# Keeping the last quarter's normalised activations in SBUF for the gMLP layer's Strassen-style operand sums, moving the pool hand-over into that product, and dropping one pre-split output-weight block

A Trainium2 kernel in Tile, reviewed for correctness before it was run.

## The reference

~~~python
import jax, jax.numpy as jnp
from jax import lax
import numpy as np
D_MODEL = 1024
BATCH = 1
SEQ = 2048
DEPTH = 2
N_A_LAYERS = DEPTH // 2
N_B_LAYERS = DEPTH - N_A_LAYERS
EPS = 1e-6
CHUNK = 128
A_WIDTH = 2 * D_MODEL
A_GROUP_WIDTH = 256
A_GROUPS = A_WIDTH // A_GROUP_WIDTH
HEAD_DIM = 128
DILATED_GROUPS = ((128, 1), (512, 4), (2048, 16))
N_GROUPS = len(DILATED_GROUPS)
Q_HEADS_PER_GROUP = D_MODEL // HEAD_DIM
KV_HEADS_PER_GROUP = 2
Q_PER_KV = Q_HEADS_PER_GROUP // KV_HEADS_PER_GROUP
N_Q_HEADS = N_GROUPS * Q_HEADS_PER_GROUP
N_KV_HEADS = N_GROUPS * KV_HEADS_PER_GROUP
B_WIDTH = Q_HEADS_PER_GROUP * HEAD_DIM
BAND = 128
kernel_name = "yoco_gmlp_dilated_hybrid"
def rms_norm(x, g):
    xf = x.astype(jnp.float32)
    y = xf * lax.rsqrt(jnp.mean(xf * xf, axis=-1, keepdims=True) + EPS)
    return (y * g.astype(jnp.float32)).astype(x.dtype)
def ada_mod(c, w, b, n):
    h = jax.nn.silu(c) @ w + b
    return jnp.split(h[:, None, :], n, axis=-1)
def alibi_slopes():
    h = jnp.arange(1, N_Q_HEADS + 1, dtype=jnp.float32)
    return jnp.exp2(-8.0 * h / N_Q_HEADS)
def to_dilated(t, d):
    b, s = t.shape[:2]
    rest = t.shape[2:]
    span = d * BAND
    sp = -(-s // span) * span
    t = jnp.pad(t, [(0, 0), (0, sp - s)] + [(0, 0)] * len(rest))
    t = t.reshape((b, sp // d, d) + rest)
    t = jnp.swapaxes(t, 1, 2)
    return t.reshape((b, d, sp // span, BAND) + rest)
def from_dilated(t, s):
    b, d, nb = t.shape[:3]
    rest = t.shape[4:]
    t = t.reshape((b, d, nb * BAND) + rest)
    t = jnp.swapaxes(t, 1, 2)
    return t.reshape((b, nb * BAND * d) + rest)[:, :s]
def band_keys(t):
    prev = jnp.pad(t[:, :, :-1], [(0, 0), (0, 0), (1, 0)] + [(0, 0)] * 3)
    return jnp.concatenate([prev, t], axis=3)
def gmlp_layer(x, c, ada_w, ada_b, norm_g, w_in, sgu_g, w_s, b_s, w_out):
    bsz, s, _ = x.shape
    shift, scale, gate = ada_mod(c, ada_w, ada_b, 3)
    h = rms_norm(x, norm_g) * (1 + scale) + shift
    u, v, z = jnp.split(h @ w_in, 3, axis=-1)
    u = jax.nn.gelu(u)
    v = rms_norm(jax.nn.gelu(v), sgu_g)
    v = v.reshape(bsz, s // CHUNK, CHUNK, A_GROUPS, A_GROUP_WIDTH)
    w_causal = jnp.tril(w_s)
    mixed = jnp.einsum('gts,bcsge->bctge', w_causal, v) + b_s.T[None, None, :, :, None]
    y = u * mixed.reshape(bsz, s, A_WIDTH) * jax.nn.silu(z)
    return x + gate * (y @ w_out)
def shared_kv(x, c, ada_w, ada_b, norm_g, w_kv, k_norm_g):
    bsz, s, _ = x.shape
    shift, scale = ada_mod(c, ada_w, ada_b, 2)
    h = rms_norm(x, norm_g) * (1 + scale) + shift
    k, v = jnp.split(h @ w_kv, 2, axis=-1)
    k = rms_norm(k.reshape(bsz, s, N_KV_HEADS, HEAD_DIM), k_norm_g)
    v = v.reshape(bsz, s, N_KV_HEADS, HEAD_DIM)
    groups = []
    for g, (window, d) in enumerate(DILATED_GROUPS):
        hs = slice(g * KV_HEADS_PER_GROUP, (g + 1) * KV_HEADS_PER_GROUP)
        groups.append((band_keys(to_dilated(k[:, :, hs], d)),
                       band_keys(to_dilated(v[:, :, hs], d))))
    return groups
def dilated_group_attn(q, kb, vb, slopes, window, d):
    s = q.shape[1]
    ql = to_dilated(q, d)
    bsz, _, nb = ql.shape[:3]
    ql = ql.reshape(bsz, d, nb, BAND, KV_HEADS_PER_GROUP, Q_PER_KV, HEAD_DIM)
    sc = jnp.einsum('brnikgh,brnjkh->brnkgij', ql, kb, preferred_element_type=jnp.float32)
    i = jnp.arange(BAND)[:, None]
    j = jnp.arange(2 * BAND)[None, :]
    dq = BAND + i - j
    key_idx = (jnp.arange(nb)[:, None, None] - 1) * BAND + j
    valid = (dq >= 0) & (dq <= window // d) & (key_idx >= 0)
    bias = -slopes.astype(jnp.float32).reshape(KV_HEADS_PER_GROUP, Q_PER_KV)[:, :, None, None] \
        * (d * dq).astype(jnp.float32)
    sc = jnp.where(valid[:, None, None], sc + bias, -jnp.inf)
    m = jnp.max(sc, axis=-1, keepdims=True)
    p = jnp.exp(sc - m)
    l = jnp.sum(p, axis=-1, keepdims=True)
    o = jnp.einsum('brnkgij,brnjkh->brnikgh', p / l, vb.astype(jnp.float32))
    lse = jnp.moveaxis((m + jnp.log(l))[..., 0], -1, 3)
    o = from_dilated(o.reshape(bsz, d, nb, BAND, Q_HEADS_PER_GROUP, HEAD_DIM), s)
    lse = from_dilated(lse.reshape(bsz, d, nb, BAND, Q_HEADS_PER_GROUP), s)
    return o, lse
def dilated_layer(x, c, kv_groups, ada_w, ada_b, norm_g, w_in, q_norm_g, w_out):
    bsz, s, _ = x.shape
    shift, scale, gate = ada_mod(c, ada_w, ada_b, 3)
    h = rms_norm(x, norm_g) * (1 + scale) + shift
    qz = h @ w_in
    q = qz[..., :N_Q_HEADS * HEAD_DIM].reshape(bsz, s, N_Q_HEADS, HEAD_DIM)
    z = qz[..., N_Q_HEADS * HEAD_DIM:]
    q = rms_norm(q, q_norm_g) * (HEAD_DIM ** -0.5)
    slopes = alibi_slopes()
    outs, lses = [], []
    for g, (window, d) in enumerate(DILATED_GROUPS):
        hs = slice(g * Q_HEADS_PER_GROUP, (g + 1) * Q_HEADS_PER_GROUP)
        kb, vb = kv_groups[g]
        o, lse = dilated_group_attn(q[:, :, hs], kb, vb, slopes[hs], window, d)
        outs.append(o)
        lses.append(lse)
    alpha = jax.nn.softmax(jnp.stack(lses), axis=0)
    o = jnp.sum(alpha[..., None] * jnp.stack(outs), axis=0).astype(x.dtype)
    y = o.reshape(bsz, s, B_WIDTH) * jax.nn.silu(z)
    return x + gate * (y @ w_out)
def setup_inputs(seed: int = 0) -> dict:
    key = jax.random.key(seed)
    ks = jax.random.split(key, 24)
    nrm = lambda k, shape, sc: jax.random.normal(k, shape, jnp.float32) * sc
    D = D_MODEL
    return {
        "x": nrm(ks[0], (BATCH, SEQ, D), 1.0),
        "c": nrm(ks[1], (BATCH, D), 1.0),
        "a_ada_w": nrm(ks[2], (N_A_LAYERS, D, 3 * D), 0.5 * D ** -0.5),
        "a_ada_b": nrm(ks[3], (N_A_LAYERS, 3 * D), 0.01),
        "a_norm_g": 1.0 + nrm(ks[4], (N_A_LAYERS, D), 0.05),
        "a_w_in": nrm(ks[5], (N_A_LAYERS, D, 3 * A_WIDTH), D ** -0.5),
        "a_sgu_g": 1.0 + nrm(ks[6], (N_A_LAYERS, A_WIDTH), 0.05),
        "a_w_spatial": nrm(ks[7], (N_A_LAYERS, A_GROUPS, CHUNK, CHUNK), 0.5 * CHUNK ** -0.5),
        "a_b_spatial": 1.0 + nrm(ks[8], (N_A_LAYERS, A_GROUPS, CHUNK), 0.01),
        "a_w_out": nrm(ks[9], (N_A_LAYERS, A_WIDTH, D), A_WIDTH ** -0.5),
        "kv_ada_w": nrm(ks[10], (D, 2 * D), 0.5 * D ** -0.5),
        "kv_ada_b": nrm(ks[11], (2 * D,), 0.01),
        "kv_norm_g": 1.0 + nrm(ks[12], (D,), 0.05),
        "w_kv": nrm(ks[13], (D, 2 * N_KV_HEADS * HEAD_DIM), D ** -0.5),
        "k_norm_g": 1.0 + nrm(ks[14], (HEAD_DIM,), 0.05),
        "b_ada_w": nrm(ks[15], (N_B_LAYERS, D, 3 * D), 0.5 * D ** -0.5),
        "b_ada_b": nrm(ks[16], (N_B_LAYERS, 3 * D), 0.01),
        "b_norm_g": 1.0 + nrm(ks[17], (N_B_LAYERS, D), 0.05),
        "b_w_in": nrm(ks[18], (N_B_LAYERS, D, N_Q_HEADS * HEAD_DIM + B_WIDTH), D ** -0.5),
        "b_q_norm_g": 1.0 + nrm(ks[19], (N_B_LAYERS, HEAD_DIM), 0.05),
        "b_w_out": nrm(ks[20], (N_B_LAYERS, B_WIDTH, D), B_WIDTH ** -0.5),
    }
def reference(x, c, a_ada_w, a_ada_b, a_norm_g, a_w_in, a_sgu_g, a_w_spatial, a_b_spatial,
              a_w_out, kv_ada_w, kv_ada_b, kv_norm_g, w_kv, k_norm_g, b_ada_w, b_ada_b,
              b_norm_g, b_w_in, b_q_norm_g, b_w_out):
    kv_groups = None
    for layer in range(DEPTH):
        if layer < N_A_LAYERS:
            x = gmlp_layer(x, c, a_ada_w[layer], a_ada_b[layer], a_norm_g[layer], a_w_in[layer],
                           a_sgu_g[layer], a_w_spatial[layer], a_b_spatial[layer], a_w_out[layer])
        else:
            if layer == N_A_LAYERS:
                kv_groups = shared_kv(x, c, kv_ada_w, kv_ada_b, kv_norm_g, w_kv, k_norm_g)
            lb = layer - N_A_LAYERS
            x = dilated_layer(x, c, kv_groups, b_ada_w[lb], b_ada_b[lb], b_norm_g[lb], b_w_in[lb],
                              b_q_norm_g[lb], b_w_out[lb])
    return x
_drawn_inputs = setup_inputs
def setup_inputs(seed=0):
    import zlib
    import numpy as np
    out = dict(_drawn_inputs(seed))
    spreads = {}
    factors = {'a_ada_b': 8.0,
     'a_norm_g': 5.043,
     'a_sgu_g': 8.0,
     'a_b_spatial': 8.0,
     'kv_ada_b': 8.0,
     'kv_norm_g': 8.0,
     'k_norm_g': 8.0,
     'b_ada_b': 8.0,
     'b_norm_g': 8.0,
     'b_q_norm_g': 8.0}
    for name, (base, spread) in spreads.items():
        noise = np.random.default_rng([zlib.crc32(name.encode()), seed]).standard_normal(out[name].shape)
        drawn = base * np.exp(spread * noise) if base else spread * noise
        out[name] = __import__('jax').numpy.asarray(drawn.astype(out[name].dtype))
    for name, factor in factors.items():
        out[name] = (out[name] * factor).astype(out[name].dtype)
    return out
~~~

## The kernel before

This version passed the check below.

Parts that the change does not touch are left out, as marked.

~~~python
from contextlib import ExitStack, nullcontext
from itertools import chain
import numpy as np
import concourse.bacc as bacc
import concourse.bass as bass
import concourse.tile as tile
from concourse import mybir
from concourse.bass_utils import run_bass_kernel_spmd
from concourse.masks import make_identity
from concourse._compat import with_exitstack
F32 = mybir.dt.float32
F32R = mybir.dt.float32r
AF = mybir.ActivationFunctionType
ALU = mybir.AluOpType
AX = mybir.AxisListType
P = 128
D = 1024
S = 2048
AW = 2048
NQ = 4
TPQ = 4
QT = TPQ * P
NT = S // P
KT = D // P
EPS = 1e-6
NH = 24
DIL = (1, 4, 16)
BIG = 1.0e30
@with_exitstack
def trunk(ctx, tc, out, x, c, a_ada_w, a_ada_b, a_norm_g, a_w_in, a_sgu_g, a_w_spatial,
# ... lines 31 to 39 left out
    cp = ctx.enter_context(tc.tile_pool(name="cp", bufs=1))
    big = ctx.enter_context(tc.tile_pool(name="big", bufs=6))
    wp = ctx.enter_context(tc.tile_pool(name="wp", bufs=8))
    rp = ctx.enter_context(tc.tile_pool(name="rp", bufs=6))
    ep = ctx.enter_context(tc.tile_pool(name="ep", bufs=6))
    bp = ctx.enter_context(tc.tile_pool(name="bp", bufs=2))
    sp = ctx.enter_context(tc.tile_pool(name="sp", bufs=4))
    tp = ctx.enter_context(tc.tile_pool(name="tp", bufs=8))
    ps = ctx.enter_context(tc.tile_pool(name="ps", bufs=4, space=bass.MemoryType.PSUM))
    dp = ctx.enter_context(tc.tile_pool(name="dp", bufs=1, space=bass.MemoryType.DRAM))
    one = tc.alloc_tile_pool(name="one", bufs=1, side="right")
    cb = tc.alloc_tile_pool(name="cb", bufs=5)
    xp, ap_ = cb, None
    x1d = dp.tile([S, D], F32, name="x1d")
    kvd = dp.tile([S, 3, 512], F32, name="kvd")
    qd = [dp.tile([S, 2, 520], F32, name=f"qd{g}") for g in range(3)]
    od = [dp.tile([S, D], F32, name=f"od{g}") for g in range(3)]
    std = [dp.tile([S, 16], F32, name=f"std{g}") for g in range(3)]
    zd = dp.tile([S, D], F32, name="zd")
    gd = dp.tile([2, D], F32, name="gd")
    wod = dp.tile([2, KT, P, 2, 512], F32, name="wod")
    hd = dp.tile([2, P, KT, 256], F32, name="hd")
    hh = dp.tile([2, P, KT, QT], F32, name="hh")
    vh = dp.tile([2 * QT, AW], F32, name="vh")
    yd = [dp.tile([P, 2 * KT, QT], F32, name=f"yd{h}") for h in range(2)]
    wtd = dp.tile([2, 7, 4, P, 2, 512], F32, name="wtd")
    wt = [[dp.tile([512, 512], F32, name=f"wt{b}_{i}") for i in range(4)] for b in range(6)]
    fillers = []
    def fill(n):
        for _ in range(n):
            if not fillers:
                return
            g = fillers.pop(0)
# ... lines 73 to 77 left out
    rate = [0, 0]
    def tick(part=1.0):
        rate[1] += rate[0] * part
        n = int(rate[1])
        rate[1] -= n
# ... lines 83 to 91 left out
    def evt(name, dt=F32):
        return ep.tile([P, 512], dt, tag="ev", name=name)
    def pst(name, tag="a"):
        return ps.tile([P, 512], F32, tag=tag, name=name)
    ident = cp.tile([P, P], F32, name="ident")
    make_identity(nc, ident)
    ones = cp.tile([P, 1], F32, name="ones")
    nc.vector.memset(ones, 1.0)
    mhalf = cp.tile([P, 16], F32, name="mhalf")
    nc.vector.memset(mhalf, -0.5)
    def columns(rows, nm):
# ... lines 103 to 112 left out
        t = cp.tile([P, o], F32, name=f"cols{nm}")
        nc.vector.tensor_copy(t, pv[:, 0:o])
        return [t[:, i:i + r.shape[0] // P] for i, r in zip(off, rows)]
    def load_x(t):
        xt = xp.tile([P, D], F32, tag="xin", name=f"x_{t}")
# ... lines 118 to 121 left out
    sc = cp.tile([P, KT], F32, name="sc")
    xts += [load_x(1)]
    late = {}
    def late_constants():
# ... lines 126 to 129 left out
        gqk = cp.tile([P, 1], F32, name="gqk")
        nc.vector.tensor_scalar(gqk, kn, qn, float(P) ** -0.5, ALU.mult, ALU.mult)
        b_s = cp.tile([P, 8, P], F32, name="b_s")
# ... lines 133 to 135 left out
    dist = cp.tile([P, 256], F32, name="dist")
# ... lines 137 to 142 left out
    slopes = cp.tile([P, NH], F32, name="slopes")
    for h in range(NH):
        nc.gpsimd.memset(slopes[:, h:h + 1], 2.0 ** (-8.0 * (h + 1) / NH) * DIL[h // 8])
    upto = cp.tile([P, P], F32, name="upto")
# ... lines 147 to 149 left out
    def ada_acc(res, w, c0, nm, slots=None):
        acc = evt(f"acc_{nm}")
        def load(k):
            wt = xp.tile([P, 2, 512], F32, tag="xin", name=f"aw_{nm}{k}") if slots is None else slots[:, k // 2]
# ... lines 154 to 185 left out
    def ada_col(dst, w, c0, bo, nm):
        for h in range(2):
            res = []
            yield from ada_acc(res, w, c0 + h * 512, f"{nm}{h}")
            def sums(h=h, acc=res[0]):
                ks = slice(h * 4, h * 4 + 4)
                s4 = column_sums(acc, f"{nm}{h}")
# ... lines 193 to 198 left out
    def ada_gate(w, b, i, nm, slots=None):
        for h in range(2):
# ... lines 201 to 204 left out
            nc.sync.dma_start(row, b[:, 2 * D + h * 512:2 * D + (h + 1) * 512])
            def total(h=h, cs=cs, row=row, acc=res[0]):
                pg = pst(f"pg_{nm}{h}")
                nc.tensor.matmul(pg[0:1, :], ones, acc, start=True, stop=True)
# ... lines 209 to 211 left out
    def bcast(src, nm):
        t = bp.tile([P, 512], F32, tag="bc", name=nm)
        nc.sync.dma_start(t, src.broadcast_to([P, 512]))
        return t
    def rstd_of(ssq, n, width, nm):
        t = sp.tile([P, 16], F32, tag="rs", name=nm)
# ... lines 218 to 224 left out
    def wunits(w, k0, n0, nm, nk=KT, ordered=False):
        us = []
        for kk in range(nk):
            u = wp.tile([P, 2, 512], F32R, tag="w", name=f"w_{nm}{kk}")
            raw = rp.tile([P, 512], F32, tag="raw", name=f"raw_{nm}{kk}")
# ... lines 230 to 238 left out
    def store_late(n):
        for s in stores:
            s[0] += 1
        with tc.issue_after(last_ld[0].ins):
            while stores and stores[0][0] >= n:
                stores.pop(0)[1]()
    def mm3(pt, lh, ll, u, first, last, more=False):
        for a, w, f, e in ((lh, 0, first, False), (lh, 1, False, False), (ll, 0, False, last)):
            last_mm[0] = nc.tensor.matmul(pt, a, u[:, w, :], start=f, stop=e, skip_group_check=more)
    def dense(hs, w, n0, nm, evac, early=None, ready=None, begun=()):
        pts = {}
        for kh, (hh, hl) in enumerate(hs):
# ... lines 251 to 271 left out
    def dense_f(hh, hl, w, n0, nm, evac):
        pts = [pst(f"pd_{nm}_{i}", "d") for i in range(2)]
        for kk in range(0, KT, 4):
            for j in range(0, 4, 2):
                u = wp.tile([P, 2, 2, 256], F32R, tag="w", name=f"w_{nm}{kk + j}")
                raw = rp.tile([P, 2, 256], F32, tag="raw", name=f"raw_{nm}{kk + j}")
# ... lines 278 to 292 left out
    def combine_weights(blocks, where):
        todo = [(b, k) for b in blocks for k in range(4)]
        quads = {}
        def load(i):
# ... lines 297 to 299 left out
            for r in range(2):
# ... lines 301 to 305 left out
                else:
                    t = xp.tile([P, 2, 512], F32, tag="xin", name=f"cw{b}{k}{r}")
# ... lines 308 to 340 left out
    jobs, wo = [], {}
    def presplit(todo, tiles, ahead=1):
        us, raws = {}, {}
        for i in range(len(todo) + 1 + ahead):
            if i > ahead:
                nc.sync.dma_start(todo[i - ahead - 1][1], us.pop(i - ahead - 1).bitcast(F32))
            if i < len(todo):
                raws[i] = tiles(i, 0)
                with tc.issue_after(last_ld[0].ins):
                    nc.sync.dma_start(raws[i], todo[i][0])
            j = i - ahead
            if 0 <= j < len(todo):
                us[j] = tiles(j, 1)
                split(us[j][:, 0, :], us[j][:, 1, :], raws.pop(j))
# ... lines 355 to 357 left out
    def spare_tiles():
        t = one.tile([P, 8, 512], F32R, tag="big", name="pre")
        return lambda i, u: (t[:, 4 + 2 * (i % 2):6 + 2 * (i % 2), :] if u else t[:, i % 4, :].bitcast(F32))
    def own_tiles(nm):
        return lambda i, u: (wp.tile([P, 2, 512], F32R, tag="w", name=f"w{nm}s{i}") if u else
                             rp.tile([P, 512], F32, tag="raw", name=f"raw{nm}{i}"))
    def presplit_a():
        todo = [(a_w_out[(8 * h + 4 * r + k) * P:(8 * h + 4 * r + k + 1) * P, c * 512:(c + 1) * 512], wtd[h, 4 + r + c, k])
                for h in range(2) for r, c in ((0, 0), (1, 0), (1, 1)) for k in range(4)]
        return presplit(todo, own_tiles("a"))
    made = [False]
    def combine_out():
        def load(i):
            h, k = divmod(i, 4)
            q = []
            for r in range(2):
                t = cb.tile([P, 2, 512], F32, tag="xin", name=f"co{h}{k}{r}")
                nc.sync.dma_start(t, a_w_out[(8 * h + 4 * r + k) * P:(8 * h + 4 * r + k + 1) * P, :]
                                  .rearrange("p (c n) -> p c n", c=2))
                q += [t[:, c, :] for c in range(2)]
            return q
        nxt = load(0)
        yield
        yield
        for h in range(2):
            for k in range(4):
                t1, t3, t4, t2 = nxt
                if 4 * h + k < 7:
                    nxt = load(4 * h + k + 1)
                def keep(*todo):
                    us = []
                    for i, t in todo:
                        u = wp.tile([P, 2, 512], F32R, tag="w", name=f"cs{h}{k}{i}")
# ... lines 391 to 393 left out
                    for i, u in us:
                        nc.sync.dma_start(wtd[h, i, k], u.bitcast(F32))
                for o, a, b in ((t1, t3, t1), (t3, t2, t3), (t2, t2, t1), (t4, t4, t2)):
                    nc.vector.tensor_tensor(o, a, b, ALU.subtract)
                yield
                yield from keep((0, t1), (1, t2))
                yield from keep((2, t3), (3, t4))
        made[0] = True
    def y_parts(mt):
        return [{"11": m[:, 0:4, 0:256], "12": m[:, 4:8, 0:256],
                 "21": m[:, 0:4, 256:512], "22": m[:, 4:8, 256:512]} for m in mt]
    def y_op(Q, n):
        return big.tile([P, 2, 2, 4, 256], F32R, tag="big", name=f"yo{Q}{n}")
    def y_sums(f):
        nc.vector.tensor_tensor(f["21"], f["21"], f["22"], ALU.add)
        nc.vector.tensor_tensor(f["11"], f["21"], f["11"], ALU.subtract)
        nc.vector.tensor_tensor(f["12"], f["12"], f["11"], ALU.subtract)
    def o_weights(Q, w, h):
        if Q < 2 and w[0] != "t":
            return wunits(a_w_out, 8 * h + 4 * (w[0] == "2"), 512 * (w[1] == "2"), f"o{Q}{w}{h}_", 4)
        place = {"t1": 0, "t2": 1, "t3": 2, "t4": 3, "11": 4, "21": 5, "22": 6}
        us = []
        for k in range(4):
            u = wp.tile([P, 2, 512], F32R, tag="w", name=f"w_o{Q}{w}{h}_{k}")
            last_ld[0] = nc.sync.dma_start(u.bitcast(F32), wtd[h, place[w], k])
            us.append(u)
        return us
    def dense_o(Q, ops, fs, evac, loads, hook, after, begun=None):
        x, y = ([pst(f"pd_o{Q}{c}{i}", "d") for i in range(2)] for c in "ab")
        def weights(w, h):
            return o_weights(Q, w, h)
        nxt = [begun] if begun else []
        def product(pts, a, w, first, then, at=None, rows=()):
            for h in range(2):
                us = nxt.pop() if nxt else weights(w, h)
                if h:
                    store_late(0)
                    if then is after:
                        nxt.append(then())
                todo = [(k, i) for k in range(4) for i in range(2)]
                if h in rows:
                    todo.sort(key=lambda ki: ki[1])
# ... lines 436 to 479 left out
        w = [rp.tile([P, 512], F32, tag="raw", name=f"ow{Q}{i}") for i in range(2)]
# ... lines 481 to 491 left out
    def load_wo(n, q):
        if q % 2 == 0:
            wo[n, q // 2] = big.tile([P, 4, 2, 512], F32R, tag="big", name=f"wo{n}{q // 2}")
        h = q % 2 * 2
        nc.sync.dma_start(wo[n, q // 2][:, h:h + 2].bitcast(F32), wod[n, 2 * q:2 * q + 2].rearrange("k p t c -> p k t c"))
    def sum_tile(nm):
        return tp.tile([P, 520], F32, tag="st", name=f"st_{nm}")
    def dense_s(ops, b, nm, evac):
# ... lines 500 to 505 left out
        src.update({f"t{i + 1}": (wt[b][i], 0, 0) for i in range(4)})
        def product(pts, a, w, first):
            us = wunits(*src[w], f"{nm}{w}_", 4)
            store_late(5)
# ... lines 510 to 549 left out
    def dense_s2(ops, bs, nm, evac, late):
        x, y = ([pst(f"pd_{nm}{c}{i}", "d") for i in range(2)] for c in "ab")
        def weights(b, w):
            m_, n0 = block_of(b)
            src = {"11": (m_, 0, n0), "21": (m_, 4, n0), "22": (m_, 4, n0 + 512)}
            src.update({f"t{i + 1}": (wt[b][i], 0, 0) for i in range(4)})
            return wunits(*src[w], f"{nm}{b}{w}_", 4)
        def product(pts, a, b, w, first, us=None):
            us = us or weights(b, w)
            store_late(5)
# ... lines 560 to 575 left out
        def put(b, r, src, n):
            for i in range(2):
                evac(b, i + r, src[i], n)
        b0, b1 = bs
        product(x, "11", b0, "11", True)
        u = {b0: copy(x, "u0")}
        ready = weights(b0, "t4")
        late[0]()
        product(y, "22", b0, "t4", True, ready)
        w = {b0: copy(y, "w0")}
        ready = weights(b0, "21")
        late[1]()
        product(x, "12", b0, "21", False, ready)
        put(b0, 0, x, 0)
        ready = weights(b1, "11")
        late[2]()
        product(y, "11", b1, "11", True, ready)
        u[b1] = copy(y, "u1")
        product(x, "s2", b0, "t2", True)
        add(u[b0], x, u[b0])
        late[3]()
        product(y, "12", b1, "21", False)
        put(b1, 0, y, 0)
        late[4]()
        x, y = y, x
        for b in bs:
            if b == b1:
                product(x, "22", b, "t4", True)
                w[b] = copy(x, "w1")
                product(y, "s2", b, "t2", True)
                add(u[b], y, u[b])
            else:
                x, y = y, x
            product(x, "s3", b, "t3", True)
            v = tmp(f"v{b}")
            add(v, x, u[b])
            add(w[b], [t[:, 0:512] for t in v], w[b])
            put(b, 2, w[b], 0)
            product(y, "s1", b, "t1", True)
            add(v, y, v)
            put(b, 2, v, 1)
            add(u[b], y, u[b])
            product(x, "s4", b, "22", True)
            add(u[b], x, u[b])
            put(b, 0, u[b], 1)
            x, y = y, x
    def gate_raw(g, kind):
        nm = f"{'uz'[kind]}h{g}"
        raw = {}
        def load(n, pool, tag, src):
            raw[n] = pool.tile([P, 4, P], F32, tag=tag, name=f"raw_{nm}{n}")
# ... lines 627 to 630 left out
        raw["t1"], raw["t2"] = (bp.tile([P, 4, P], F32, tag="bc", name=f"{nm}t{i}") for i in "12")
# ... lines 632 to 638 left out
    def gate_block(g, kind, ops, put, raw, after, hooks={}):
# ... lines 640 to 642 left out
        def product(pt, a, w, first):
            u = wp.tile([P, 2, 4, P], F32R, tag="w", name=f"w_{nm}{w}")
# ... lines 645 to 682 left out
    def dense_v(b, ops, put, after):
# ... lines 684 to 710 left out
        for a, q, first, take in (("11", "11", True, copy), ("12", "21", False, c11), ("22", "t4", True, None),
                                  ("s2", "t2", True, add_u), ("s3", "t3", True, c21), ("s1", "t1", True, c22),
                                  ("s4", "22", False, c12)):
            us = wunits(*src[q], f"{nm}{q}_", 4)
            if take is None:
                z = [pst(f"pd_{nm}z{i}") for i in range(4)]
            store_late(1)
            hi, lo = ops[a]
            for pr, pts in ((0, x), (1, y)) if take else ((0, z[0:2]), (1, z[2:4])):
                for k in range(4):
                    for i in range(2):
                        sl = slice((2 * pr + i) * P, (2 * pr + i + 1) * P)
                        mm3(pts[i], hi[:, k, sl], lo[:, k, sl], us[k], first and k == 0, k == 3, True)
                    tick(0.25)
                for i in range(2 if take else 0):
                    take(2 * pr + i, pts[i])
            if q in after:
                after[q]()
    def bigr(nm):
        return big.tile([P, KT, QT], F32R, tag="big", name=nm)
    def op_tile(nm, pool=big):
        t = pool.tile([P, 2, 4, QT], F32R, tag="big", name=f"op{nm}")
        return t[:, 0], t[:, 1]
    def normed_T(Q, aff, tile_of, put, lag=2):
        xT = one.tile([P, KT, QT], F32, tag="big", name=f"xT{Q}")
        sq = sp.tile([P, 16], F32, tag="sqa", bufs=1, name=f"sqa{Q}")
        xts = {}
        def load(t):
            xts[t] = tile_of(t)
            with tc.issue_after(last_ld[0].ins):
                nc.sync.dma_start(xts[t], x[(Q * TPQ + t) * P:(Q * TPQ + t + 1) * P, :])
        load(0)
        yield
        for t in range(TPQ):
            if t + 1 < TPQ:
                load(t + 1)
            yield
            with tc.issue_after(last_split[0].ins):
                nc.scalar.activation(xts[t], xts[t], AF.Square, accum_out=sq[:, t:t + 1])
        with tc.issue_after(last_ld[0].ins):
            for k in range(0, KT, 2):
                nc.sync.dma_start(xT[:, k:k + 2, :], x_t[k * P:(k + 2) * P, Q * QT:(Q + 1) * QT]
                                  .rearrange("(k p) t -> p k t", p=P))
        yield
        r = rstd_of(sq[:, 0:TPQ], TPQ, D, f"r_a{Q}")
        yield
        dg = evt(f"rd{Q}").rearrange("p (t c) -> p t c", t=TPQ)
        for t in range(TPQ):
            nc.gpsimd.tensor_scalar(dg[:, t, :], ident, r[:, t:t + 1], None, ALU.mult)
        one_ = evt(f"on{Q}")[:, 0:P]
        nc.vector.memset(one_, 1.0)
        for _ in range(lag):
            yield
        pr = pst(f"pr_a{Q}")
        for t in range(TPQ):
            nc.tensor.matmul(pr[:, t * P:(t + 1) * P], one_, dg[:, t, :], start=True, stop=True)
        rr = bp.tile([P, QT], F32, tag="bc", name=f"rr{Q}")
        nc.scalar.activation(rr, pr, AF.Copy)
        yield
        for k in range(KT):
            nc.vector.tensor_tensor(xT[:, k, :], xT[:, k, :], rr, ALU.mult)
            h = evt(f"h_a{Q}{k}")
            nc.vector.tensor_scalar(h, xT[:, k, :], aff[0][:, k:k + 1], aff[1][:, k:k + 1], ALU.mult, ALU.add)
            put(k, h)
            yield
    def hi_lo(hi, lo, h):
        nc.scalar.activation(hi, h, AF.Copy)
        nc.gpsimd.tensor_tensor(lo, h, hi.bitcast(F32), ALU.subtract)
    def make_h(half, aff, ops):
        def put(k, h):
# ... lines 781 to 783 left out
        return normed_T(1 + half, aff, lambda t: cb.tile([P, D], F32, tag="xin", name=f"xa{half}{t}"), put, 5 if half else 2)
    def sums_h(ops, n):
        def load(i):
            k = i % 4
            f = fs[i] = {}
            for ns in (((("21", "22"), ("11",)), (("11", "21"), ("12", "22")))[i // 4]):
                t = cb.tile([P, 2, QT], F32, tag="xin", name=f"fh{i}{ns[0]}")
                for c, n in enumerate(ns):
                    f[n] = t[:, c, :]
                    with tc.issue_after(last_ld[0].ins):
                        nc.sync.dma_start(f[n], hh[int(n[0]) - 1, :, 4 * (int(n[1]) - 1) + k, :])
        def keep(n, k, src):
            split(ops[n][0][:, k, :], ops[n][1][:, k, :], src)
        add = lambda o, a, b, op: nc.vector.tensor_tensor(o, a, b, op)
# ... lines 798 to 817 left out
    def new_ops(nm):
        t = [big.tile([P, 2, 2, 4, 256], F32R, tag="big", name=f"ho{nm}{i}") for i in range(4)]
        return {n: (t[i // 2][:, i % 2, 0], t[i // 2][:, i % 2, 1])
                for i, n in enumerate(("11", "12", "s2", "s3", "22", "s1", "s4"))}
    def norm_T2(xts, pr, hk, keep, nm):
        tok = slice(pr * 256, pr * 256 + 256)
        pts = []
# ... lines 825 to 838 left out
        for k2, pt in zip(range(0, KT, 2), pts):
            hf = keep[pr, k2] = sum_tile(f"{nm}{k2}")[:, 0:512].rearrange("p (k t) -> p k t", k=2)
            for kk in range(2):
                nc.scalar.activation(hf[:, kk, :], pt[:, kk, :], AF.Identity,
                                     scale=affb[0][:, k2 + kk:k2 + kk + 1],
                                     bias=affb[1][:, k2 + kk:k2 + kk + 1])
    def make_ops(ops, keep, nm):
        def put(name, js, src):
            hi, lo = ops[name][0][:, js, :], ops[name][1][:, js, :]
            nc.scalar.activation(hi, src, AF.Copy)
            nc.vector.tensor_tensor(lo, src, hi.bitcast(F32), ALU.subtract)
        for j in (0, 2):
# ... lines 851 to 865 left out
            yield
            put("s3", js, r0)
            nc.vector.tensor_tensor(r1, r1, h1, ALU.subtract)
            yield
            put("s4", js, r1)
            yield
    wst = cp.tile([P, 8, P], F32, name="wst")
    def spatial_weights():
        for g in range(8):
            ws = evt(f"ws{g}")
            nc.sync.dma_start(ws[:, 0:P], a_w_spatial[0, g])
            pw = pst(f"pw{g}")
            nc.tensor.transpose(pw[:, 0:P], ws[:, 0:P], ident)
            nc.vector.tensor_copy(wst[:, g, :], pw[:, 0:P])
            nc.gpsimd.affine_select(wst[:, g, :], wst[:, g, :], pattern=[[1, P]],
                                    compare_op=ALU.is_ge, fill=0.0, base=0, channel_multiplier=-1)
    def make_hA(res, Q, aff):
        hA = (bigr(f"hAh{Q}"), bigr(f"hAl{Q}"))
        res["hA"] = hA
        def put(k, h):
            nc.sync.dma_start(hd[:, :, k, :].rearrange("c p t -> p c t"), h.rearrange("p (c t) -> p c t", c=2))
            hi_lo(hA[0][:, k, :], hA[1][:, k, :], h)
        return normed_T(Q, aff, lambda t: ap_.tile([P, D], F32, tag=("kT", "qT")[t % 2], bufs=1, name=f"xa{Q}{t}"), put)
    def sums_A(Q, hA, m):
        m[1] = big.tile([P, TPQ, D], F32, tag="big", name=f"m{Q}_1")
        t = [big.tile([P, 2, 2, 4, 256], F32R, tag="big", name=f"sA{Q}{i}") for i in range(2)]
        m[0] = big.tile([P, TPQ, D], F32, tag="big", name=f"m{Q}_0")
        ops = {n: (t[i // 2][:, i % 2, 0], t[i // 2][:, i % 2, 1]) for i, n in enumerate(("s2", "s3", "s1", "s4"))}
        part = {"11": (0, 0), "12": (4, 0), "21": (0, 256), "22": (4, 256)}
        f = {}
        for i, (n, (k, c)) in enumerate(part.items()):
            hi, lo = (h[:, k:k + 4, c:c + 256] for h in hA)
            if n != "21":
                ops[n] = hi, lo
            f[n] = m[1][:, i, :].rearrange("p (k t) -> p k t", k=4)
        def loads(*names):
            with tc.issue_after(last_ld[0].ins):
                for n in names:
                    k, c = part[n]
                    nc.sync.dma_start(f[n], hd[c // 256, :, k:k + 4, :])
        s = {"s1": f["22"], "s3": f["21"], "s2": f["11"], "s4": f["12"]}
        sub = lambda e, o, a, b, op=ALU.subtract: e.tensor_tensor(s[o], a, b, op)
        def later():
            loads("11", "12")
            sub(nc.vector, "s1", f["21"], f["22"], ALU.add)
        def sums():
            sub(nc.gpsimd, "s3", f["11"], f["21"])
            sub(nc.vector, "s2", s["s1"], f["11"])
            split(*ops["s2"], s["s2"])
            sub(nc.gpsimd, "s4", f["12"], s["s2"])
        def rest(*names):
            for n in names:
                split(*ops[n], s[n])
        return ops, [lambda: loads("21", "22"), later, sums, lambda: rest("s4", "s3"), lambda: rest("s1")]
    def v_evac(Q, m, sqv, j):
        def ev(t, pt):
            mb = m[j // 2][:, t, (j % 2) * 512:(j % 2 + 1) * 512]
            nc.scalar.activation(mb, pt, AF.Gelu_apprx_tanh)
            jk = evt(f"jk{Q}_{j}_{t}")
            nc.scalar.activation(jk, mb, AF.Square, accum_out=sqv[t][:, j:j + 1])
        return ev
    def v_tiles(Q):
        m = [None if Q else big.tile([P, TPQ, D], F32, tag="big", name=f"m{Q}_{h}") for h in range(2)]
        return m, [sp.tile([P, 16], F32, tag="sqv", name=f"sqv{Q}_{t}") for t in range(TPQ)]
    def begin(aff):
        w = a_ada_w[0].rearrange("(k p) (s n) -> p k s n", p=P, s=3)
        hA = (bigr("hAh0"), bigr("hAl0"))
        hf = big.tile([P, KT, QT], F32, tag="big", name="hf0")
        pts = [pst(f"pd_v00_{t}", "d") for t in range(TPQ)]
        aws, ws = {}, {}
        def load_aw(c):
            aws[c] = big.tile([P, KT, 2, 256], F32, tag="big", name=f"aw{c}")
# ... lines 938 to 941 left out
        def load_w(c):
            ws[c] = wp.tile([P, 2, 512], F32, tag="w", name=f"wf{c}")
# ... lines 944 to 994 left out
        sq = sp.tile([P, 16], F32, tag="sqa", bufs=1, name="sqa0")
        rs = []
        def squares(t):
            j = wp.tile([P, D], F32, tag="w", name=f"sqj_a{t}")
# ... lines 999 to 1031 left out
        for c in range(4):
# ... lines 1033 to 1046 left out
            if more:
                with tc.issue_after(last.ins):
                    for k in range(0 if c else 2, KT):
                        last = add(c + 1, k)
            for i, (k, t) in enumerate(todo):
                mm = product(k, t)
                if i == 1 and c and more:
                    transposes(c + 1, (1,))
                if i == (3 if c == 0 else 5) and more:
                    with tc.issue_after(mm.ins), tc.issue_after(last.ins):
                        last = affine(c + 1)
                    if c:
                        with tc.issue_after(last.ins):
                            low(2 * c - 2)
                            low(2 * c - 1)
            high(2 * c)
            high(2 * c + 1)
        m, sqv = v_tiles(0)
        ev = v_evac(0, m, sqv, 0)
        for t in range(TPQ):
            ev(t, pts[t])
        for k in range(4, KT):
            low(k)
        return hA, m, sqv, ends
    def layer_A(Q, hA, m, sqv, j0):
        if Q:
            ops, sums = sums_A(Q, hA, m)
            ev = [v_evac(Q, m, sqv, j) for j in range(4)]
            dense_s2(ops, (4, 5), f"v{Q}", lambda b, t, src, n: ev[2 * (b - 4) + n](t, src[:, 0:512]), sums)
            rate[0] = 4.0
        for j in range(j0, 0 if Q else 4):
            with ExitStack() as behind:
                if Q == 0 and j == 1:
                    for i in ends:
                        behind.enter_context(tc.issue_after(i.ins))
                dense([hA], a_w_in, AW + j * 512, f"v{Q}{j}", v_evac(Q, m, sqv, j))
        for t in range(TPQ):
            nc.vector.tensor_reduce(sqv[t][:, 15:16], sqv[t][:, 0:4], AX.X, ALU.add)
            rv = rstd_of(sqv[t][:, 15:16], 1, AW, f"rv{Q}_{t}")
            for h in range(2):
                nc.vector.tensor_scalar(m[h][:, t, :], m[h][:, t, :], rv[:, 0:1], None, ALU.mult)
        mt = [big.tile([P, KT, QT], F32, tag="big", name=f"mt{Q}_{h}") for h in range(2)]
# ... lines 1089 to 1140 left out
        xts = [xp.tile([P, D], F32, tag="xin", name=f"xr{Q}_{t}") for t in range(TPQ)]
        return product_out(Q, yT, yo, fs, lows, xts)
    def product_out(Q, yT, yo, fs, lows, xts, begun=None):
        fast = Q >= 1
        if fast and begun is None:
            begun = o_weights(Q, "11", 0)
        def load_x1(t0=0, t1=TPQ):
            for t in range(t0, t1):
                nc.sync.dma_start(xts[t], x[(Q * TPQ + t) * P:(Q * TPQ + t + 1) * P, :])
        if not fast:
            load_x1()
        sq1 = [sp.tile([P, 16], F32, tag="sq1", name=f"sq1{Q}_{t}") for t in range(TPQ)]
# ... lines 1153 to 1156 left out
        def done(t, n, tmp):
# ... lines 1158 to 1161 left out
            if seen[t] == 2:
# ... lines 1163 to 1171 left out
                if fast and t == 0:
                    xn = big.tile([P, TPQ, D], F32, tag="big", name=f"xn{Q}")
# ... lines 1174 to 1214 left out
    def layer_half(ops, got):
# ... lines 1216 to 1218 left out
        sqh.extend(sp.tile([P, 16], F32, tag="sqv", name=f"sqh{i}").rearrange("p (t j) -> p t j", t=4) for i in range(2))
        rvh = sp.tile([P, 16], F32, tag="sqv", name="rvh")[:, 0:8]
# ... lines 1221 to 1239 left out
        for g in range(8):
            if g == 2:
# ... lines 1242 to 1244 left out
                ap_ = ctx.enter_context(tc.tile_pool(name="ap", bufs=2, reuse_waits="tile"))
# ... lines 1246 to 1248 left out
            for half in range(2):
                v = wp.tile([P, 4, 256], F32, tag="w", name=f"vc{g}{half}")
# ... lines 1251 to 1288 left out
    def load_y(Q):
        mt = [big.tile([P, KT, QT], F32, tag="big", name=f"y{Q}{h}") for h in range(2)]
        def part(h, a, b):
            with tc.issue_after(last_ld[0].ins):
                nc.sync.dma_start(mt[h][:, a:b, :], yd[Q - 1][:, 8 * h + a:8 * h + b, :])
        return mt, part
    def fetch(part):
        for h in range(2):
            for a in range(0, 8, 2):
                part(h, a, a + 2)
                yield
    def begin_y(got):
        def loads():
            mt, part = load_y(1)
            part(0, 0, 4)
# ... lines 1304 to 1313 left out
    def layer_out(Q, mt, yo, begun):
# ... lines 1315 to 1322 left out
        xr = one.tile([P, TPQ, D], F32, tag="big", name=f"xr{Q}")
        return product_out(Q, [], yo, fs, [], [xr[:, t, :] for t in range(TPQ)], begun)
    def head_norm_store(pt, nh, nm, held=False):
# ... lines 1326 to 1328 left out
        s4 = sp.tile([P, 16], F32, tag="sq", name=f"s4_{nm}")
# ... lines 1330 to 1342 left out
    def proj_B(Q, hk, hb, keep, rest, ahead, ready):
        def rows(t):
            return slice((Q * TPQ + t) * P, (Q * TPQ + t + 1) * P)
        def kvs(t, g0, n, part):
            return kvd[rows(t), g0:g0 + n // 2, :].rearrange(
                "p g (h two d) -> p g h two d", h=2, two=2)[:, :, :, part, :]
# ... lines 1349 to 1364 left out
        def ev2(t, pt):
# ... lines 1366 to 1368 left out
            for g in range(2):
                nc.sync.dma_start(kvs(t, 1 + g, 2, 1)[:, 0], vt[:, g])
        def kv_block(n, early=None, ready=None):
            dense([hk], w_kv, n * 512, f"kv{Q}{n}", (ev0, ev1, ev2)[n], early, ready)
        def q_block(g):
            def ev(t, src, n):
# ... lines 1375 to 1381 left out
                s4 = sp.tile([P, 16], F32, tag="sq", name=f"s4_{nm}")
# ... lines 1383 to 1415 left out
        if Q == 1:
            rate[0] = 1.2
            slots = one.tile([P, 4, 2, 512], F32, tag="big", name="gbw")
# ... lines 1419 to 1441 left out
    stat = [cp.tile([P, 16, 16], F32, name=f"stat{g}") for g in range(3)]
# ... lines 1443 to 1465 left out
    def att_kv(g, b):
        prev, nk, _ = geom(g, b)
        pool, tag = (wp, "w") if aside[0] or xp is None else (xp, "xin")
        kv = pool.tile([P, 2, 512], F32, tag=tag, name=f"kv{g}_{b}")
# ... lines 1470 to 1473 left out
    def att_q(g, b, kh):
        qt = ap_.tile([P, 520], F32, tag="qt", name=f"qt{g}_{b}_{kh}")
        nc.sync.dma_start(qt, blk_rows(qd[g], g, b)[:, kh, :])
        return qt
    def att_1(u):
        g, b, kh = u["id"]
        _, nk, _ = geom(g, b)
        if kh == 0:
# ... lines 1482 to 1485 left out
            kT = ap_.tile([P, 2, 2, 2, P], F32R, tag="kT", bufs=1, name=f"kT{g}_{b}")
# ... lines 1487 to 1492 left out
        rt = sp.tile([P, 16], F32, tag="rt", name=f"rt{g}_{b}_{kh}")
# ... lines 1494 to 1498 left out
        qT = ap_.tile([P, 2, 512], F32R, tag="qT", bufs=1, name=f"qT{g}_{b}_{kh}")
# ... lines 1500 to 1506 left out
    def att_2(u):
# ... lines 1508 to 1511 left out
        for c in range(nk):
# ... lines 1513 to 1515 left out
            else:
                nm = f"pr{g}_{b}_{kh}{c}"
                pr = (sum_tile(nm)[:, 0:512].rearrange("p (h j) -> p h j", h=hp) if u["alt"] else
                      ap_.tile([P, hp, w], F32, tag="pr", name=nm))
# ... lines 1520 to 1566 left out
    def att_3(u):
# ... lines 1568 to 1577 left out
        if u["wrap"]:
# ... lines 1579 to 1581 left out
            for c in range(nk):
                pT = ap_.tile([P, hp, nk, P], F32, tag="pT", name=f"pT{g}_{b}_{kh}{c}")
# ... lines 1584 to 1590 left out
        for c in range(nk):
# ... lines 1592 to 1595 left out
            pT = ap_.tile([P, hp, nk, P], F32, tag="pT", name=f"pT{g}_{b}_{kh}{c}")
# ... lines 1597 to 1674 left out
    def finish():
        gb = [bcast(gd[1:2, n * 512:(n + 1) * 512], f"gb{n}") for n in range(2)]
        st2 = sw[:, 2]
        mn, den = sw[:, 3, :, 0:8], sw[:, 3, :, 8:16]
        def weights(t0, t1):
            ts_ = slice(t0, t1)
            if t0 == 0:
# ... lines 1682 to 1702 left out
        def load(t):
# ... lines 1704 to 1706 left out
            for g in (0, 2):
                og[g] = pool.tile([P, D], F32, tag=tag, name=f"og{t}_{g}")
                nc.sync.dma_start(og[g], od[g][rw, :])
            if t == 1:
                og["z"] = [rp.tile([P, 512], F32, tag="raw", name=f"zt1_{n}") for n in range(2)]
                for n in range(2):
                    nc.sync.dma_start(og["z"][n], zd[rw, n * 512:(n + 1) * 512])
            else:
                og["z"] = pool.tile([P, D], F32, tag=tag, name=f"zt{t}")
# ... lines 1716 to 1733 left out
        ogs, ys, ybs, ends_ = {}, {}, {}, []
        def first():
            yield from weights(0, NT - TPQ)
            ogs[0] = load(0)
# ... lines 1738 to 1740 left out
            ys[0] = prepare(0, ogs[0])
        def last():
            yield from attend_local(NQ - 1, False, True)
            yield from weights(NT - TPQ, NT)
        def make_yb(t):
            yb = ybs[t] = big.tile([P, 2, KT, P], F32R, tag="big", name=f"yb{t}")
# ... lines 1747 to 1768 left out
        for t in range(NT):
            rw = slice(t * P, (t + 1) * P)
            yb = ybs[t]
            for n in range(2):
                ns = slice(n * 512, (n + 1) * 512)
                xr = rp.tile([P, 512], F32, tag="raw", name=f"xr1{t}_{n}")
# ... lines 1775 to 1793 left out
                o_ = rp.tile([P, 512], F32, tag="raw", name=f"of{t}_{n}")
# ... lines 1795 to 1799 left out
    affa, affk, affb = (tuple(cp.tile([P, KT], F32, name=f"aff{n}{i}") for i in range(2))
# ... lines 1801 to 1805 left out
    def side_work():
        yield from delayed(rest_of_ada())
        yield from combine_weights((2, 1, 0, 3), "both")
    hA, m, sqv, ends = begin(affa)
    late_constants()
    spatial_weights()
    fillers.append(side_work())
    rate[0] = 2.2
    def earlier():
        p = presplit_b(1, own_tiles("b"))
        for n, _ in enumerate(chain(joint(1), near(1, True), attend_local(2, True))):
            if n % 10 == 9:
                next(p, None)
            yield
        yield from p
    got, ops_h = {}, {}
    for Q in range(NQ):
        if Q in (0, 3):
            if Q:
                one.release()
                xp = ctx.enter_context(tc.tile_pool(name="xp", bufs=4, side="right", reuse_waits="tile"))
                fillers.append(earlier())
                rate[0] = 0.0
            hk, hb, keep, rest, ahead_kv = layer_A(Q, hA, m, sqv, 1 if Q == 0 else 0)
        else:
            if Q == 1:
                layer_half(ops_h, got)
                drain()
                rate[0] = 0.0
            else:
                fillers.append(attend_local(1, True, False, False))
                rate[0] = 3.1
            hk, hb, keep, rest, ahead_kv = layer_out(Q, got.pop("mt"), got.pop("yo", {}), got.pop("begun", None))
        if Q > 0:
            drain()
        aside[0] = False
        nxt = {}
        def ahead(Q=Q):
            if Q == 0:
# ... lines 1845 to 1866 left out
_INS = ("x", "c", "a_ada_w", "a_ada_b", "a_norm_g", "a_w_in", "a_sgu_g", "a_w_spatial",
        "a_b_spatial", "a_w_out", "kv_ada_w", "kv_ada_b", "kv_norm_g", "w_kv", "k_norm_g",
        "b_ada_w", "b_ada_b", "b_norm_g", "b_w_in", "b_q_norm_g", "b_w_out")
_OUTS = (((1, S, D), np.float32),)
def kernel(**inputs):
# ... lines 1872 to 1876 left out
    ins = [nc.dram_tensor(f"in_{n}_dram", np.asarray(inputs[n]).shape,
# ... lines 1878 to 1881 left out
    ins.append(nc.dram_tensor("in_w_uz_dram", w_uz.shape, mybir.dt.from_np(w_uz.dtype),
                              kind="ExternalInput").ap())
    ins.append(nc.dram_tensor("in_x_t_dram", x_t.shape, mybir.dt.from_np(x_t.dtype), kind="ExternalInput").ap())
    outs = [nc.dram_tensor(f"out_{i}_dram", shape, mybir.dt.from_np(np.dtype(dt)),
# ... lines 1886 to 1891 left out
~~~

## The change

For quarter 3 the affine-normalised activations stay in the `xT` tile, and `sums_A` forms s1 to s4 in place there instead of storing them to the DRAM tile `hd` and reloading them into `m[1]`. The pool `one` is released, and `xp` opened in its place, only after the last sum has been split. Separately, block "11" of `a_w_out` is now split on the fly for every quarter, so `wtd` holds six places rather than seven and `presplit_a` does less DRAM traffic.

~~~diff
--- before.py
+++ after.py
@@ -57,13 +57,12 @@
     std = [dp.tile([S, 16], F32, name=f"std{g}") for g in range(3)]
     zd = dp.tile([S, D], F32, name="zd")
     gd = dp.tile([2, D], F32, name="gd")
     wod = dp.tile([2, KT, P, 2, 512], F32, name="wod")
-    hd = dp.tile([2, P, KT, 256], F32, name="hd")
     hh = dp.tile([2, P, KT, QT], F32, name="hh")
     vh = dp.tile([2 * QT, AW], F32, name="vh")
     yd = [dp.tile([P, 2 * KT, QT], F32, name=f"yd{h}") for h in range(2)]
-    wtd = dp.tile([2, 7, 4, P, 2, 512], F32, name="wtd")
+    wtd = dp.tile([2, 6, 4, P, 2, 512], F32, name="wtd")
     wt = [[dp.tile([512, 512], F32, name=f"wt{b}_{i}") for i in range(4)] for b in range(6)]
     fillers = []
     def fill(n):
         for _ in range(n):
@@ -361,10 +360,10 @@
     def own_tiles(nm):
         return lambda i, u: (wp.tile([P, 2, 512], F32R, tag="w", name=f"w{nm}s{i}") if u else
                              rp.tile([P, 512], F32, tag="raw", name=f"raw{nm}{i}"))
     def presplit_a():
-        todo = [(a_w_out[(8 * h + 4 * r + k) * P:(8 * h + 4 * r + k + 1) * P, c * 512:(c + 1) * 512], wtd[h, 4 + r + c, k])
-                for h in range(2) for r, c in ((0, 0), (1, 0), (1, 1)) for k in range(4)]
+        todo = [(a_w_out[(8 * h + 4 * r + k) * P:(8 * h + 4 * r + k + 1) * P, c * 512:(c + 1) * 512], wtd[h, 3 + r + c, k])
+                for h in range(2) for r, c in ((1, 0), (1, 1)) for k in range(4)]
         return presplit(todo, own_tiles("a"))
     made = [False]
     def combine_out():
         def load(i):
@@ -408,11 +407,11 @@
         nc.vector.tensor_tensor(f["21"], f["21"], f["22"], ALU.add)
         nc.vector.tensor_tensor(f["11"], f["21"], f["11"], ALU.subtract)
         nc.vector.tensor_tensor(f["12"], f["12"], f["11"], ALU.subtract)
     def o_weights(Q, w, h):
-        if Q < 2 and w[0] != "t":
+        if w[0] != "t" and (Q < 2 or w == "11"):
             return wunits(a_w_out, 8 * h + 4 * (w[0] == "2"), 512 * (w[1] == "2"), f"o{Q}{w}{h}_", 4)
-        place = {"t1": 0, "t2": 1, "t3": 2, "t4": 3, "11": 4, "21": 5, "22": 6}
+        place = {"t1": 0, "t2": 1, "t3": 2, "t4": 3, "21": 4, "22": 5}
         us = []
         for k in range(4):
             u = wp.tile([P, 2, 512], F32R, tag="w", name=f"w_o{Q}{w}{h}_{k}")
             last_ld[0] = nc.sync.dma_start(u.bitcast(F32), wtd[h, place[w], k])
@@ -586,18 +585,16 @@
         ready = weights(b0, "21")
         late[1]()
         product(x, "12", b0, "21", False, ready)
         put(b0, 0, x, 0)
-        ready = weights(b1, "11")
-        late[2]()
-        product(y, "11", b1, "11", True, ready)
+        product(y, "11", b1, "11", True)
         u[b1] = copy(y, "u1")
         product(x, "s2", b0, "t2", True)
         add(u[b0], x, u[b0])
-        late[3]()
+        late[2]()
         product(y, "12", b1, "21", False)
         put(b1, 0, y, 0)
-        late[4]()
+        late[3]()
         x, y = y, x
         for b in bs:
             if b == b1:
                 product(x, "22", b, "t4", True)
@@ -730,10 +727,12 @@
         return big.tile([P, KT, QT], F32R, tag="big", name=nm)
     def op_tile(nm, pool=big):
         t = pool.tile([P, 2, 4, QT], F32R, tag="big", name=f"op{nm}")
         return t[:, 0], t[:, 1]
-    def normed_T(Q, aff, tile_of, put, lag=2):
+    def normed_T(Q, aff, tile_of, put, lag=2, kept=None):
         xT = one.tile([P, KT, QT], F32, tag="big", name=f"xT{Q}")
+        if kept is not None:
+            kept["h"] = xT
         sq = sp.tile([P, 16], F32, tag="sqa", bufs=1, name=f"sqa{Q}")
         xts = {}
         def load(t):
             xts[t] = tile_of(t)
@@ -768,9 +767,9 @@
         nc.scalar.activation(rr, pr, AF.Copy)
         yield
         for k in range(KT):
             nc.vector.tensor_tensor(xT[:, k, :], xT[:, k, :], rr, ALU.mult)
-            h = evt(f"h_a{Q}{k}")
+            h = evt(f"h_a{Q}{k}") if kept is None else xT[:, k, :]
             nc.vector.tensor_scalar(h, xT[:, k, :], aff[0][:, k:k + 1], aff[1][:, k:k + 1], ALU.mult, ALU.add)
             put(k, h)
             yield
     def hi_lo(hi, lo, h):
@@ -882,42 +881,42 @@
     def make_hA(res, Q, aff):
         hA = (bigr(f"hAh{Q}"), bigr(f"hAl{Q}"))
         res["hA"] = hA
         def put(k, h):
-            nc.sync.dma_start(hd[:, :, k, :].rearrange("c p t -> p c t"), h.rearrange("p (c t) -> p c t", c=2))
             hi_lo(hA[0][:, k, :], hA[1][:, k, :], h)
-        return normed_T(Q, aff, lambda t: ap_.tile([P, D], F32, tag=("kT", "qT")[t % 2], bufs=1, name=f"xa{Q}{t}"), put)
-    def sums_A(Q, hA, m):
+        return normed_T(Q, aff, lambda t: ap_.tile([P, D], F32, tag=("kT", "qT")[t % 2], bufs=1, name=f"xa{Q}{t}"), put,
+                        kept=res)
+    def sums_A(Q, hA, m, h_):
         m[1] = big.tile([P, TPQ, D], F32, tag="big", name=f"m{Q}_1")
         t = [big.tile([P, 2, 2, 4, 256], F32R, tag="big", name=f"sA{Q}{i}") for i in range(2)]
         m[0] = big.tile([P, TPQ, D], F32, tag="big", name=f"m{Q}_0")
         ops = {n: (t[i // 2][:, i % 2, 0], t[i // 2][:, i % 2, 1]) for i, n in enumerate(("s2", "s3", "s1", "s4"))}
         part = {"11": (0, 0), "12": (4, 0), "21": (0, 256), "22": (4, 256)}
         f = {}
-        for i, (n, (k, c)) in enumerate(part.items()):
+        for n, (k, c) in part.items():
             hi, lo = (h[:, k:k + 4, c:c + 256] for h in hA)
             if n != "21":
                 ops[n] = hi, lo
-            f[n] = m[1][:, i, :].rearrange("p (k t) -> p k t", k=4)
-        def loads(*names):
-            with tc.issue_after(last_ld[0].ins):
-                for n in names:
-                    k, c = part[n]
-                    nc.sync.dma_start(f[n], hd[c // 256, :, k:k + 4, :])
+            f[n] = h_[:, k:k + 4, c:c + 256]
         s = {"s1": f["22"], "s3": f["21"], "s2": f["11"], "s4": f["12"]}
         sub = lambda e, o, a, b, op=ALU.subtract: e.tensor_tensor(s[o], a, b, op)
-        def later():
-            loads("11", "12")
-            sub(nc.vector, "s1", f["21"], f["22"], ALU.add)
+        def first():
+            with tc.issue_after(last_split[1].ins):
+                sub(nc.vector, "s1", f["21"], f["22"], ALU.add)
+            sub(nc.gpsimd, "s3", f["11"], f["21"])
         def sums():
-            sub(nc.gpsimd, "s3", f["11"], f["21"])
             sub(nc.vector, "s2", s["s1"], f["11"])
             split(*ops["s2"], s["s2"])
             sub(nc.gpsimd, "s4", f["12"], s["s2"])
         def rest(*names):
             for n in names:
                 split(*ops[n], s[n])
-        return ops, [lambda: loads("21", "22"), later, sums, lambda: rest("s4", "s3"), lambda: rest("s1")]
+        def last():
+            nonlocal xp
+            rest("s1")
+            one.release()
+            xp = ctx.enter_context(tc.tile_pool(name="xp", bufs=4, side="right", reuse_waits="tile"))
+        return ops, [first, sums, lambda: rest("s4", "s3"), last]
     def v_evac(Q, m, sqv, j):
         def ev(t, pt):
             mb = m[j // 2][:, t, (j % 2) * 512:(j % 2 + 1) * 512]
             nc.scalar.activation(mb, pt, AF.Gelu_apprx_tanh)
@@ -1067,11 +1066,11 @@
             ev(t, pts[t])
         for k in range(4, KT):
             low(k)
         return hA, m, sqv, ends
-    def layer_A(Q, hA, m, sqv, j0):
+    def layer_A(Q, hA, m, sqv, j0, h_):
         if Q:
-            ops, sums = sums_A(Q, hA, m)
+            ops, sums = sums_A(Q, hA, m, h_)
             ev = [v_evac(Q, m, sqv, j) for j in range(4)]
             dense_s2(ops, (4, 5), f"v{Q}", lambda b, t, src, n: ev[2 * (b - 4) + n](t, src[:, 0:512]), sums)
             rate[0] = 4.0
         for j in range(j0, 0 if Q else 4):
@@ -1821,13 +1820,11 @@
     got, ops_h = {}, {}
     for Q in range(NQ):
         if Q in (0, 3):
             if Q:
-                one.release()
-                xp = ctx.enter_context(tc.tile_pool(name="xp", bufs=4, side="right", reuse_waits="tile"))
                 fillers.append(earlier())
                 rate[0] = 0.0
-            hk, hb, keep, rest, ahead_kv = layer_A(Q, hA, m, sqv, 1 if Q == 0 else 0)
+            hk, hb, keep, rest, ahead_kv = layer_A(Q, hA, m, sqv, 1 if Q == 0 else 0, nxt["h"] if Q else None)
         else:
             if Q == 1:
                 layer_half(ops_h, got)
                 drain()
~~~

## The check

The check is the build for the chip, then a run in the instruction-level simulator with its race detector on. The run must end, and the outputs must be finite and agree with the reference within bounds. The ways it can end:

A. it passes
B. a data race: two accesses to the same memory (SBUF, PSUM or DRAM) that nothing orders, a PSUM bank conflict among them
C. a semaphore race: a wait that different increments can meet, or an increment or clear that is not ordered with a wait and can change what the wait sees
D. deadlock or hang: instructions wait on each other for ever, whether the build finds the cycle, the simulator stops, or the run times out
E. NaN or inf turns up in an output or on the way
F. wrong values: finite, but they differ from the reference by more than the check allows
G. a read of memory that was never written or still holds another tile's data, or an access out of bounds
H. the build refuses the kernel: no space, an operand or instruction that the hardware rules do not allow, or a check of the builder such as low-precision accumulation
I. the chip stops the program with an error

## The review, before the run

**In-place sums.** `normed_T` now writes `h = xT[:, k, :]` with a DVE op whose input and output are the same region. `hi_lo` then reads it on ScalarE and GpSimd. Later writes into `xT` are write-after-read on a tracked tile, so Tile orders them.

The algebra, by view of `h_`:
- s1 = 21 + 22 into 22.
- s3 = 11 − 21 into 21, after s1 has read 21.
- s2 = s1 − 11 into 11, after s3 has read 11.
- s4 = 12 − s2 into 12.

Each overwritten source has been read by then in trace order, even with DVE and GpSimd alternating. The values equal those formerly stored to `hd`. The views are `[P, 4, 256]`, the same shape as the old `m[1]` views, only strided by 512.

**Late hooks.** The list now has four entries. `dense_s2` calls `late[0]` to `late[3]`, with no leftover `late[4]`.
- s2 is split in `late[1]`, before product "s2".
- s4 and s3 are split in `late[2]` and s1 in `late[3]`, all before the final loop uses them.
- `product(y, "11", b1, "11", True)` loads its own weights through `us or weights(b, w)`.

**Slots of `big` (6).** hAh3 and hAl3 hold two. First writes then come in the order sA0 (s2 split), m0 (`put(b0, 0, …)`), sA1 (s4 split), m1 (`put(b1, 0, …)`). That makes six, as before, and m1 is now needed later than it was.

**Pool hand-over.** This deserves the least trust. `last()` runs `rest("s1")` before `one.release()`, so every reader of `xT` is already traced; later products read only `ops`. The new `xp` needs 4 × 4 KiB = 16 KiB, the size of the `one` slot, and waits per tile through `reuse_waits="tile"`.
- `nonlocal xp` resolves to `trunk`'s variable.
- Nothing visible in `dense_s2` uses `xp`.
- Fillers are the other possible user. `rate[0] = 0.0` until `dense_s2` returns, and `rate[1]` keeps only a fraction, so `tick` runs none. `xr3_*` comes afterwards.

Another `one` tile, such as `pre` from `spare_tiles`, could be traced between `xT3` and quarter 3. It would then wait for the longer life of `xT3`. The visible sums do not depend on such a tile, so this would cost time rather than close a cycle.

**`nxt["h"]`.** `kept["h"] = xT` is set when the generator starts, through `kept=res`. At Q = 3 the argument is evaluated before `nxt = {}` is rebound, so it is quarter 2's dictionary. At Q = 0 the conditional never touches `nxt`.

**Issue edge.** `tc.issue_after(last_split[1].ins)` needs a second entry in `last_split`, whose definition is not shown. `weights(b0, "t4")` is traced just before, so an existing entry would be set. The edge points s1 at an earlier split that does not depend on s1, so it closes no cycle. Eight `w` slots hold "11" and "t4" together.

**Output weights.** `presplit_a` writes `3 + r + c` for (1,0) and (1,1), giving places 4 and 5. These match `"21": 4, "22": 5`, inside the new extent of 6. `combine_out` writes 0 to 3. "11" goes through `wunits(a_w_out, 8 * h, 0, …, 4)`, the same rows and columns as the removed pre-split. For Q ≥ 2 it draws on `raw` (6 slots) in 4-unit groups at the start of `dense_o`. Quarter 1 already did this, with more blocks on that path.

**Other.** PSUM use and matmul flags are untouched. Hi/lo rounding is the same.

Chances: A 83%, B 2%, C 1%, D 5%, E 1%, F 2%, G 2%, H 4%, I 0%.

Forecast: A

## The result

The version passed the check. It also gave the right result on a Trainium2 chip.

## Why

The version passed the simulator with its race detector on and also gave the right result on a Trainium2 chip. The run decides the whole; the mechanisms below come from the printed lines. No run with a part left out is shown.

**In-place sums in `xT`.** `s = {"s1": f["22"], "s3": f["21"], "s2": f["11"], "s4": f["12"]}` overwrites each quadrant, so order carries the result. `first` reads 21 and 22 into 22, then 11 and 21 into 21. `sums` then turns 11 into s2 and 12 into s4. Each overwritten quadrant has had its last read by then, in code order. DVE and GpSimd alternate, and Tile derives the waits from the accesses to the tile. Swapping s3 before s1 would have made s1 equal to 11 − 21 + 22: finite, wrong values (not run).

**`h` written over its source.** `h = evt(f"h_a{Q}{k}") if kept is None else xT[:, k, :]` makes the affine step in place, element on element. Each `k` has its own slice `xT[:, k, :]`, so no later trip of that loop touches its values. `hi_lo` reads them before the sums rewrite them. The other caller, `make_h`, passes no `kept` and keeps the old path.

**Slots of `big`.** Two hold `hA`. The remaining first writes fall in this order: sA0 at the s2 split, m0 at `put(b0, 0, x, 0)`, sA1 at the s4 split, m1 at `put(b1, 0, y, 0)`. That makes six of six. `m[1]` no longer has to carry the operand quadrants, so its first write moves later.

**Pool hand-over.** `last` traces `rest("s1")`, the last use of `xT`, before `one.release()`. The new `xp` asks 4 × 4 KiB, which is what one `one` tile of 8 × 512 fp32 occupies. Leaving the release at the top of the quarter would have put it before the sums that still read `xT` (not run). `nonlocal xp` reaches `trunk`'s name; without it the later `xp.tile` calls in `trunk` would have kept the old binding. The hook is `late[3]`, so it runs before `layer_A` makes its `xr` tiles.

**Hook count.** The list has four entries and `dense_s2` calls `late[0]` to `late[3]`. A split moved behind the product that uses it would have let that product read an operand that had not been split, and a list one entry short would have failed with an index error at `late[3]` (neither was run).

**Handing over the tile.** `nxt["h"] if Q else None` is evaluated before `nxt = {}` in that trip, so at Q = 3 it reads the previous quarter's dictionary. `kept["h"] = xT` runs at the generator's first step.

**Output weights.** With (r, c) equal to (1, 0) and (1, 1), `3 + r + c` gives 4 and 5. These match `"21": 4, "22": 5` and the new extent of 6. Had only one side been renumbered, one block would have been read in the other's place, and place 6 would have lain outside the new extent (not run). Block "11" now goes to `wunits` for every quarter, with 128-row blocks 8h to 8h + 3 and columns from 0, the same block as before.

**Not settled.** The bodies of `wunits`, `split`, `dense_o` and `ahead` are not printed in full. That `last_split` has a second entry, and that no other `one` tile closes a cycle with the longer life of `xT`, is shown by the pass and not by a printed line. Whether the change saves time is not shown.

## On a chip

The chip run gave the right result, so for these inputs nothing was left open on values. A pass on the chip does not show that every timing is safe: the Trainium skill's page on VectorE says a same-engine read-after-write without a semaphore can be stale on silicon, and here that rests on the semaphores Tile generates.

## The review in hindsight

The forecast was right. The deciding step was "`last()` runs `rest("s1")` before `one.release()`, so every reader of `xT` is already traced", together with the overwrite order of the four sums and the count of six `big` slots.

One step rested on lines that are not printed. On another `one` tile between `xT3` and quarter 3 it said: "The visible sums do not depend on such a tile, so this would cost time rather than close a cycle." The added `tc.issue_after(last_split[1].ins)` places s1 behind an earlier split, by the review's own reading one of the "t4" weights, and that split needs a weight load. Tile may schedule a ready weight load ahead of a load that still waits for a slot, so the order of the code alone would not make s1 wait for such a tile; a dependency or an ordering edge from that weight load or split to such a tile would, and the tile would wait for the sums. Whether such a tile or edge exists cannot be read from the printed lines; the pass shows that no cycle arose.

## What to carry to other kernels

When a DRAM round trip is replaced by keeping the tile, list each in-place overwrite and check that the last read of the old contents comes no later in the code and that something orders the two. Then recount the slots of every pool whose tiles now live longer or are first written later, and check that a pool's release follows the last traced use. When places in a packed scratch tensor are renumbered, compute the index on the writing and the reading side with real numbers. When judging a wait as harmless, follow the ordering edges as well as the data.
